# Sequence block with S5 scan, convolution and a 32-expert routed layer

A Trainium2 kernel in Tile, and a series of changes to it. Each change is traced through the code, then its result is given.

The kernel runs a modulated normalisation, S5 and convolution branches, an output projection, and a routed layer that sends each of 1024 tokens to two of 32 experts. `route` scatters token index, output row and gate weight into `tab_d`, which is loaded as `tbs`; each expert has up to eight blocks of 128 rows there, and `nbi` holds its block count. The expert loop loads weights into five `raw` slots, splits them into high and low parts with 14 slots each, gathers 128 token rows from `h2_d` by index, transposes and multiplies them on TensorE, and scatters the weighted rows into `y_d`. A second block runs under `tc.If(nb > 1)` from the buffer `xo`, and further blocks run after the loop under `nbx > 2`. Tile orders every read and write of a buffer and hands a slot on once the earlier tile's accesses are done; the `psm` pool holds two `tp`, four gate/up and two `y` buffers.

## The inputs

The reference program's inputs, by name, type and shape:

~~~text
x: float32 [1, 1024, 1024]
c: float32 [1, 1024]
ctx: float32 [1, 256, 1024]
c_ctx: float32 [1024]
w_ada: float32 [1, 1024, 6144]
b_ada: float32 [1, 6144]
w_in: float32 [1, 1024, 4096]
s5_log_dt_f: float32 [1, 32]
s5_a_re_f: float32 [1, 32, 64]
s5_a_im_f: float32 [1, 32, 64]
s5_b_re_f: float32 [1, 32, 64, 16]
s5_b_im_f: float32 [1, 32, 64, 16]
s5_c_re_f: float32 [1, 32, 16, 64]
s5_c_im_f: float32 [1, 32, 16, 64]
s5_log_dt_b: float32 [1, 32]
s5_a_re_b: float32 [1, 32, 64]
s5_a_im_b: float32 [1, 32, 64]
s5_b_re_b: float32 [1, 32, 64, 16]
s5_b_im_b: float32 [1, 32, 64, 16]
s5_c_re_b: float32 [1, 32, 16, 64]
s5_c_im_b: float32 [1, 32, 16, 64]
s5_d: float32 [1, 32, 16]
s5_w_glu_val: float32 [1, 512, 1024]
s5_w_glu_gate: float32 [1, 512, 1024]
conv_w: float32 [1, 3, 512]
conv_w_out: float32 [1, 512, 1024]
w_o: float32 [1, 1024, 1024]
ln1_g: float32 [1, 1024]
ln1_b: float32 [1, 1024]
router_w_group: float32 [1, 1024, 4]
router_b_group: float32 [1, 4]
router_w_expert: float32 [1, 1024, 32]
router_b_expert: float32 [1, 32]
exp_w_gate: float32 [1, 32, 1024, 512]
exp_w_up: float32 [1, 32, 1024, 512]
exp_w_down: float32 [1, 32, 512, 1024]
ln2_g: float32 [1, 1024]
ln2_b: float32 [1, 1024]
~~~

## The kernel

This version passes the check below. Parts that the changes do not touch are left out, as marked.

~~~python
import math
from contextlib import ExitStack
import concourse.bass as bass
import concourse.tile as tile
from concourse import mybir
from concourse.masks import make_identity
from concourse._compat import with_exitstack
F32 = mybir.dt.float32
F32R = mybir.dt.float32r
BF16 = mybir.dt.bfloat16
I32 = mybir.dt.int32
AF = mybir.ActivationFunctionType
ALU = mybir.AluOpType
AX = mybir.AxisListType
PSUM = bass.MemoryType.PSUM
DRAM = bass.MemoryType.DRAM
P = 128
T = 1024
D = 1024
NT = T // P
NK = D // P
NE = 32
FF = 512
NPAIR = 16
CH = 8
NJ = T // CH
NJC = 32
ALPHA = 2.0 ** 0.25
EPS = 1e-6
SLOTS = 128
NB = 8
SHIFT = 64.0
MAGIC = 12582912.0
# ... lines 34 to 41 left out
def block_kernel(ctx: ExitStack, tc: tile.TileContext, I, out):
    nc = tc.nc
    V, S, G, PE = nc.vector, nc.scalar, nc.gpsimd, nc.tensor
    def pool(stack, name, bufs=1, **kw):
        return stack.enter_context(tc.tile_pool(name=name, bufs=bufs, reuse_waits="tile", **kw))
# ... lines 47 to 49 left out
    def dram(name, shape, dtype=F32):
        return scratch.tile(shape, dtype, tag=name, name=name)
    def sb(pl, name, shape, dtype=F32, **kw):
        return pl.tile(shape, dtype, tag=kw.pop("tag", name), name=name, **kw)
    xs_d = dram("xs_d", [NT, P, D])
    x1_d = dram("x1_d", [NT, P, D])
    h2_d = dram("h2_d", [T, D])
    y_d = dram("y_d", [2 * T, D])
    sig_d = dram("sig_d", [16, P, T])
    w_d = dram("w_d", [2, 2 * NPAIR, P, 384])
    r_d = dram("r_d", [2, NPAIR, P, 4, P])
    k_d = dram("k_d", [2, NPAIR, 32, 272])
    tab_d = dram("tab_d", [SLOTS, NE * NB * 4], I32)
    vb_d = dram("vb_d", [4, P, T])
    mod_d = dram("mod_d", [4, D])
# ... lines 65 to 75 left out
    def split(hi, lo, src, eng=None):
        S.activation(hi, src, AF.Copy)
        (eng or V).tensor_tensor(lo, src, hi.bitcast(F32), op=ALU.subtract)
    def mm3(ps, a, b, first, last):
        PE.matmul(ps, a[0], b[0], start=first, stop=False)
        PE.matmul(ps, a[0], b[1], start=False, stop=False)
        PE.matmul(ps, a[1], b[0], start=False, stop=last)
    def ln_stats(pl, src):
        st = sb(pl, "st", [P, 2, 6])
        V.bn_stats(st[:, 0, :], src[:, 0:512])
        V.bn_stats(st[:, 1, :], src[:, 512:1024])
        mv = sb(pl, "mv", [P, 2])
        V.bn_aggr(mv, st)
        ve = sb(pl, "ve", [P, 1])
        V.tensor_scalar(ve, mv[:, 1:2], EPS, None, op0=ALU.add)
        rs = sb(pl, "rs", [P, 1])
        G.tensor_tensor(rs, ve, neghalf, op=ALU.pow)
        return mv[:, 0:1], rs
    mid = ExitStack()
    uj = sb(pool(mid, "uj"), "uj", [P, 32, CH, 16])
# ... lines 96 to 114 left out
    def prep_small(sp):
        sh = [P, 2, NPAIR]
        def t(name):
            return sb(sp, name, sh, bufs=1)
        sa = sb(sp, "sa", [P, 6, NPAIR], bufs=1)
        S.dma_start(sa, I["s5_a"])
# ... lines 121 to 123 left out
        dt, th, kk, mag, sn, cs, t1, t2 = (t(n) for n in ("dt", "th", "kk", "mag", "sn", "cs", "t1", "t2"))
        ki = sb(sp, "ki", sh, I32, bufs=1)
        def exp_to(o, x):
            V.tensor_scalar(x, x, 88.0, -87.0, op0=ALU.min, op1=ALU.max)
            V.tensor_scalar(kk, x, LOG2E, MAGIC, op0=ALU.mult, op1=ALU.add)
            V.tensor_scalar(kk, kk, MAGIC, None, op0=ALU.subtract)
            V.scalar_tensor_tensor(t1, kk, -LN2_HI, x, op0=ALU.mult, op1=ALU.add)
            V.scalar_tensor_tensor(t1, kk, -LN2_LO, t1, op0=ALU.mult, op1=ALU.add)
            V.tensor_scalar(ki, kk, 127.0, None, op0=ALU.add)
            V.tensor_scalar(ki, ki, 23, None, op0=ALU.logical_shift_left)
            V.tensor_scalar(o, t1, 1.0 / 5040, None, op0=ALU.mult)
            for n in (720, 120, 24, 6, 2, 1):
                V.scalar_tensor_tensor(o, o, 1.0 / n, t1, op0=ALU.add, op1=ALU.mult)
            V.scalar_tensor_tensor(o, o, 1.0, ki.bitcast(F32), op0=ALU.add, op1=ALU.mult)
# ... lines 138 to 149 left out
        for n in range(5, 0, -1):
            sg = -1.0 if n % 2 else 1.0
            V.scalar_tensor_tensor(sn, sn, sg / math.factorial(2 * n + 1), t2, op0=ALU.add, op1=ALU.mult)
            V.scalar_tensor_tensor(cs, cs, sg / math.factorial(2 * n), t2, op0=ALU.add, op1=ALU.mult)
# ... lines 154 to 191 left out
        b1 = sb(sp, "b1", [P, 2, NPAIR, 16], bufs=1)
        def bro(ap):
            return ap.unsqueeze(3).to_broadcast([P, 2, NPAIR, 16])
        bre, bim = sbm[:, 0:2], sbm[:, 2:4]
        V.tensor_tensor(bb[:, 0], bro(fr), bre, op=ALU.mult)
# ... lines 197 to 207 left out
    def ada_piece(n):
        w = sb(rawp, "raw", [P, NK, 256])
        ld(w, I["w_ada"][n])
        return w
    mt_ps = sb(ps1, "mt", [P, 16, 2])
    def mod_out(q):
        V.scalar_tensor_tensor(modT[:, q, :], mt_ps[:, q, :], 0.0 if q < 8 else 1.0,
                               bT[:, q:q + 1].to_broadcast([P, 2]), op0=ALU.add, op1=ALU.add)
    for x, n in enumerate((0, 4, 1, 5, 2, 6, 3, 7)):
        w = ada_piece(n)
        if x % 3 != 2:
# ... lines 219 to 223 left out
            for q in (2 * n, 2 * n + 1):
                PE.transpose(mt_ps[:, q, :], mrow[:, (q - 2 * n) * P:(q - 2 * n + 1) * P], ident[0:2, 0:2])
        else:
            acc = sb(lp, "acc", [P, 2, 256])
            for v in range(2):
# ... lines 229 to 240 left out
    def ln_tile(src, off, pos):
# ... lines 242 to 251 left out
        V.tensor_scalar(xn, xt, mu, rs, op0=ALU.subtract, op1=ALU.mult)
        which = 0 if pos is not None else 1
        for q in range(2):
            pt = sb(ps1, "tp", [P, 4, P], bufs=3)
# ... lines 256 to 264 left out
            V.tensor_copy(a, tm)
            (G if q else V).tensor_tensor(b, tm, a.bitcast(F32), op=ALU.subtract)
    CO = T - 2 * P
    for j in range(2):
# ... lines 269 to 307 left out
    def gemm_unit(u):
        w = sb(rawq, "raw", [P, NK, P])
        ld(w, I["w_r"][u])
        wh, wl = sb(wq, "wh", [P, NK, P], F32R), sb(wq, "wl", [P, NK, P], F32R)
        split(wh, wl, w, G)
        pg = [sb(ps2, f"g{n}", [P, 512], bufs=2) for n in range(2)]
        for n in range(2):
            for k in range(NK):
                mm3(pg[n], (wh[:, k, :], wl[:, k, :]), (hh[:, k, n * 512:(n + 1) * 512], hl[:, k, n * 512:(n + 1) * 512]),
                    k == 0, k == NK - 1)
        return pg
    def merge_unit(u):
        pg = gemm_unit(12 + u)
        for n in range(2):
            sg = sb(sgp, "sg", [P, 512])
            S.activation(sg, pg[n], AF.Sigmoid)
            S.dma_start(sig_d[u, :, n * 512:(n + 1) * 512], sg)
# ... lines 325 to 334 left out
    QN = 4
    full = [P, QN, CH, 16]
    def cmul(eng, n, q, tab, d, lo, a, b, c_, d_, op_re, op_im):
        sl = slice(QN * q, QN * q + QN)
        def pw(r):
            return tab[:, d, r, sl, lo:lo + CH].unsqueeze(3).to_broadcast(full)
        def mt(ap):
            return ap[:, sl].unsqueeze(2).to_broadcast(full)
        re, im, x, y = (sb(sp, f"c{n}{z}", full) for z in "rixy")
        eng.tensor_tensor(re, pw(0), mt(a), op=ALU.mult)
# ... lines 345 to 348 left out
        eng.tensor_tensor(im, im, y, op=op_im)
        return re, im
    def store(dst, hi, lo):
        for n, s_ in enumerate((hi, lo)):
            ld(dst(n), s_.bitcast(F32))
    def prep_v(q, d):
        tab, lo = (pd, 1) if d == 0 else (pa, 0)
        br, bi = bb[:, 0, d], bb[:, 1, d]
        vv = cmul(V, 0, q, tab, d, lo, br, bi, bi, br, ALU.subtract, ALU.add)
        for r in range(2):
            pt = sb(ps2, "t", [P, 4, P], bufs=4)
            for z in range(4):
                PE.transpose(pt[:, z, :], vv[r][:, z].rearrange("p a b -> p (a b)"), ident)
            svh, svl = sb(sp, "svh", [P, 8, 64], F32R, bufs=2), sb(sp, "svl", [P, 8, 64], F32R, bufs=2)
            split(svh, svl, pt.rearrange("p z (g n) -> p (z g) n", g=2))
            dr = (2 * d + r) * 64
            store(lambda n: w_d[n, 8 * q:8 * q + 8, :, dr:dr + 64].rearrange("g s n -> s g n"), svh, svl)
    def prep_r(q):
# ... lines 367 to 376 left out
        for z in range(QN):
            for n, (d, r) in enumerate(((0, 0), (0, 1), (1, 0), (1, 1))):
                PE.matmul(k0[:, z, :], bps[d][:, r, z, :], (scm[:, d] if r == 0 else ncim[:, d])[:, QN * q + z, :],
                          start=(n == 0), stop=(n == 3))
        dd = sb(sp, "dd", [32, QN, 16])
# ... lines 382 to 384 left out
        for d in range(2):
            tab, lo = (pa, 1) if d == 0 else (pd, 0)
            cr, ci, ni = scm[:, d], scm[:, 2 + d], ncim[:, d]
            rr = cmul(G if d else V, d, q, tab, d, lo, cr, ci, ni, cr, ALU.subtract, ALU.subtract)
            pk = sb(ps2, "t", [P, 4, P], bufs=4)
            for z in range(4):
                for r in range(2):
                    PE.matmul(pk[0:32, z, :], bps[d][:, r, z, :],
                              rr[r][:, z].rearrange("p a b -> p (a b)"), start=(r == 0), stop=(r == 1))
            dst = kk[:, :, 9:17, :] if d == 0 else kk[:, :, 0:8, :]
            S.activation(dst, pk[0:32].rearrange("p a (t c) -> p a t c", t=CH), AF.Copy)
            for r in range(2):
                rh, rl = (sb(sp, f"r{x}", [P, QN, P], F32R, bufs=2) for x in "hl")
                split(rh, rl, rr[r].rearrange("p q a b -> p q (a b)"), G if r else V)
                store(lambda n: r_d[n, sl, :, 2 * d + r, :].rearrange("q p t -> p q t"), rh, rl)
        kh, kl = (sb(sp, f"k{x}", [32, QN, 272], F32R) for x in "hl")
        split(kh, kl, kk.rearrange("p q t c -> p q (t c)"))
        store(lambda n: k_d[n, sl].rearrange("q p x -> p q x"), kh, kl)
    def prep_m():
        for s in range(CH):
            for n in range(2):
                ld(w_d[n, :, s * 16:(s + 1) * 16, 256:384],
                   k_d[n].rearrange("q (h c) x -> (q h) c x", h=2)[:, :, (8 - s) * 16:(16 - s) * 16])
# ... lines 408 to 417 left out
    def s5_in(pr):
# ... lines 419 to 444 left out
        for d in range(2):
            for src, dst, n in ((pv, vs, NJ), (pc, vc, NJC)):
                s_ = src[:, 2 * d:2 * d + 2, :]
                o_ = dst[:, 1:n + 1, :].rearrange("p j (d r q) -> p d r q j", d=2, r=2)[:, d, :, pr, :]
                if n == NJ:
                    S.activation(o_, s_ if d == 0 else s_[:, :, ::-1], AF.Copy)
                else:
                    V.tensor_copy(o_, s_ if d == 0 else s_[:, :, ::-1])
    def scan_step(buf, i):
        cur = buf[:, i, :].rearrange("p (d r q) -> p d r q", d=2, r=2)
        new = buf[:, i + 1, :].rearrange("p (d r q) -> p d r q", d=2, r=2)
        a = sb(s5w, "sa1", [P, 2, 2, NPAIR], bufs=2)
        b = sb(s5w, "sa2", [P, 2, 2, NPAIR], bufs=2)
        V.tensor_tensor(a, cur, ca, op=ALU.mult)
        V.tensor_tensor(b, cur[:, :, ::-1, :], cb, op=ALU.mult)
        V.tensor_tensor(new, new, a, op=ALU.add)
        V.tensor_tensor(new, new, b, op=ALU.add)
    def conv_unit(m):
# ... lines 463 to 473 left out
        L = T - P
        V.scalar_tensor_tensor(ac[:, P:T], v[:, 0:L], w0, ac[:, P:T], op0=ALU.mult, op1=ALU.add)
        V.scalar_tensor_tensor(ac[:, 0:L], v[:, P:T], w2, ac[:, 0:L], op0=ALU.mult, op1=ALU.add)
        def edge(t_, t0):
            return t_[:, t0 * P:(t0 + 1) * P].rearrange("p (r j) -> p r j", j=8)
        a0, a7, v0, v7 = edge(ac, 0), edge(ac, 7), edge(v, 0), edge(v, 7)
        V.scalar_tensor_tensor(a0[:, :, 1:8], v7[:, :, 0:7], w0, a0[:, :, 1:8], op0=ALU.mult, op1=ALU.add)
# ... lines 481 to 514 left out
    def readout(pr):
# ... lines 516 to 521 left out
        for d in range(2):
# ... lines 523 to 525 left out
            split(sh_[:, 2 * d:2 * d + 2], sl_[:, 2 * d:2 * d + 2], src, G)
        py = sb(ps2, "t", [P, 512], bufs=4)[:, 0:256]
        for dr in range(4):
            mm3(py, (sh_[:, dr, :], sl_[:, dr, :]), (r[:, 0, dr, :], r[:, 1, dr, :]), dr == 0, dr == 3)
        yv = uj[:, 2 * pr:2 * pr + 2].rearrange("p g s c -> p (g s c)")
        V.tensor_add(yv, yv, py)
    for m in range(4):
        conv_unit(m)
# ... lines 534 to 553 left out
    late = pool(ctx, "late")
    g2 = sb(late, "g2b", [P, D])
    lg = sb(late, "lg", [P, NT, 36])
    tbs = sb(late, "tbs", [P, NE, NB, 4], I32)
    nbi = sb(late, "nbi", [P, NE], I32)
    nbm = sb(late, "nbm", [P, 1], I32)
    mg = ExitStack()
    mgp = pool(mg, "mg")
# ... lines 562 to 566 left out
    ps4 = pool(ph4, "ps4", space=PSUM)
    fill = sb(gt, "fill", [P, NE * NB, 4], I32, bufs=1)
    G.memset(fill, -1)
    G.memset(fill[:, :, 2:4], 0)
# ... lines 571 to 609 left out
            V.tensor_mul(sgb, po, sgb)
            V.tensor_mul(sga, pv, sgm)
            V.tensor_add(sga, sga, sgb)
            split(mh[:, m, c], ml[:, m, c], sga)
        ada_rest(2 * m)
        ada_rest(2 * m + 1)
    ph4.close()
    yo.close()
    POOL_LO = ((1, 1), (3, 1), (4, 1), (5, 1))
    ph5 = ExitStack()
    op = pool(ph5, "wo", side="right")
    o2 = pool(ph5, "o2", 2, side="right")
    q1 = pool(ph5, "rq", side="right")
    ps5 = pool(ph5, "ps5", space=PSUM)
    woh, wol = sb(op, "woh", [P, NK, D], F32R), sb(op, "wol", [P, NK, D], F32R)
    for i in range(NK):
        w = sb(o2, "ow", [P, D])
        ld(w, I["w_o"][i])
        split(woh[:, i], wol[:, i], w, G if i % 2 else V)
    bc = {}
    for n, nm in enumerate(("g1", "sh2", "sc2")):
        bc[nm] = sb(op, nm, [P, D])
        ld(bc[nm], mod_d[n].partition_broadcast(P))
    V.tensor_scalar(bc["sc2"], bc["sc2"], 1.0, None, op0=ALU.add)
    ld(g2, mod_d[3].partition_broadcast(P))
    l1g, l1b = sb(op, "l1g", [P, D]), sb(op, "l1b", [P, D])
    ld(l1g, I["ln1_g"].partition_broadcast(P))
    ld(l1b, I["ln1_b"].partition_broadcast(P))
    rw = sb(op, "rw", [P, NK, 36])
    ld(rw, I["w_rt"])
    rb = sb(op, "rb", [P, 36])
    ld(rb, I["b_rt"].partition_broadcast(P))
    ii = sb(q1, "ii", [P, P], I32)
    G.iota(ii, [[1, P]], base=0, channel_multiplier=0)
    iota = sb(q1, "iota", [P, P])
    V.tensor_copy(iota, ii)
    i64 = sb(q1, "i64", [P, 8])
    V.tensor_scalar(i64, iota[:, 0:8], -SHIFT, None, op0=ALU.add)
    ent = sb(q1, "ent", [P, NT, 2, 4], I32)
    G.memset(ent, 0)
    G.iota(ent[:, :, :, 0], [[P, NT], [0, 2]], base=0, channel_multiplier=1)
    G.iota(ent[:, :, :, 1], [[P, NT], [T, 2]], base=0, channel_multiplier=1)
    pid = sb(q1, "pid", [P, 1], I32)
    G.iota(pid, [[0, 1]], base=0, channel_multiplier=1)
    pidf = sb(q1, "pidf", [P, 1])
    V.tensor_copy(pidf, pid)
    lt = sb(q1, "lt", [P, P], BF16)
    V.tensor_scalar(lt, iota, pidf, None, op0=ALU.is_gt)
    onb = sb(q1, "onb", [P, P], BF16)
    V.memset(onb, 1.0)
    mb = sb(q1, "mb", [P, NT, NE], BF16)
    slot = sb(q1, "slot", [P, NT, 2], I32)
    tab_rows = tab_d.rearrange("s (r f) -> (s r) f", f=4)
    def route(i0, n):
        def t(name, *w):
            full_ = sb(q1, name, [P, 4] + list(w))
            return full_[:, 0:n]
        def bro(ap, w):
            return ap.to_broadcast([P, n, w])
        def first_max(vals, w, mx, oh, tmp, idx):
            io = i64[:, 0:w].unsqueeze(1).to_broadcast([P, n, w])
            V.tensor_reduce(mx, vals, axis=AX.X, op=ALU.max)
            V.tensor_tensor(tmp, vals, bro(mx, w), op=ALU.is_equal)
            V.scalar_tensor_tensor(tmp, tmp, -SHIFT, io, op0=ALU.mult, op1=ALU.add)
            V.tensor_reduce(idx, tmp, axis=AX.X, op=ALU.min)
            V.tensor_scalar(idx, idx, SHIFT, None, op0=ALU.add)
            V.tensor_tensor(oh, io, bro(idx, w), op=ALU.is_equal)
        ts = slice(i0, i0 + n)
        gl, el = lg[:, ts, 0:4], lg[:, ts, 4:36]
        gm, gi, go, gt_ = t("gm", 1), t("gi", 1), t("go", 4), t("gt", 4)
        first_max(gl, 4, gm, go, gt_, gi)
        ge, gs = t("ge", 4), t("gs", 1)
        V.tensor_tensor(ge, gl, bro(gm, 4), op=ALU.subtract)
        S.activation(ge, ge, AF.Exp)
        es4, es = t("es4", 4, 8), t("es", 8)
        V.tensor_tensor(es4, el.rearrange("p n (g e) -> p n g e", g=4), go.unsqueeze(3).to_broadcast([P, n, 4, 8]), op=ALU.mult)
        V.tensor_reduce(es, es4.rearrange("p n g e -> p n e g"), axis=AX.X, op=ALU.add)
        em, ep, sm = t("em", 1), t("ep", 8), t("sm", 1)
        V.tensor_reduce(em, es, axis=AX.X, op=ALU.max)
        V.tensor_tensor(ep, es, bro(em, 8), op=ALU.subtract)
        S.activation(ep, ep, AF.Exp)
        V.tensor_reduce(gs, ge, axis=AX.X, op=ALU.add)
        V.reciprocal(gs, gs)
        V.tensor_reduce(sm, ep, axis=AX.X, op=ALU.add)
        V.reciprocal(sm, sm)
        V.tensor_tensor(ep, ep, bro(sm, 8), op=ALU.mult)
        m1, o1, m2, o2_, tmp, id2 = t("m1", 1), t("o1", 8), t("m2", 1), t("o2", 8), t("tmp", 8), t("id2", 2)
        first_max(ep, 8, m1, o1, tmp, id2[:, :, 0:1])
        e2 = t("e2", 8)
        V.scalar_tensor_tensor(e2, o1, -2.0, ep, op0=ALU.mult, op1=ALU.add)
        first_max(e2, 8, m2, o2_, tmp, id2[:, :, 1:2])
        k2 = t("k2", 2, 32)
        for x, o_ in enumerate((o1, o2_)):
            V.tensor_tensor(k2[:, :, x].rearrange("p n (g e) -> p n g e", g=4), go.unsqueeze(3).to_broadcast([P, n, 4, 8]),
                            o_.unsqueeze(2).to_broadcast([P, n, 4, 8]), op=ALU.mult)
        V.tensor_tensor(mb[:, ts], k2[:, :, 0], k2[:, :, 1], op=ALU.add)
        pr = sb(ps5, "rt", [P, NT, NE])
        for i in range(n):
            PE.matmul(pr[:, i, :], lt, mb[:, i0 + i, :], start=True, stop=(i0 + i == 0))
            for j in range(i0 + i):
                PE.matmul(pr[:, i, :], onb, mb[:, j, :], start=False, stop=(j == i0 + i - 1))
        ws = t("ws", 1)
        V.tensor_add(ws, m1, m2)
        V.reciprocal(ws, ws)
        V.tensor_mul(ws, ws, gs)
        wv = ent.bitcast(F32)
        for x, m_ in enumerate((m1, m2)):
            V.tensor_mul(wv[:, ts, x, 2:3], m_, ws)
        g64, bs, ps_, bk = t("g64", 1), t("bs", 2), t("ps", 2), t("bk", 2)
        V.tensor_scalar(g64, gi, 64.0, 72.0 * SHIFT, op0=ALU.mult, op1=ALU.add)
        V.scalar_tensor_tensor(bs, id2, 8.0, bro(g64, 2), op0=ALU.mult, op1=ALU.add)
        V.tensor_tensor(k2, k2, pr[:, 0:n].unsqueeze(2).to_broadcast([P, n, 2, NE]), op=ALU.mult)
        V.tensor_reduce(ps_, k2, axis=AX.X, op=ALU.add)
        V.tensor_scalar(bk, ps_, 1.0 / SLOTS, -63.5 / SLOTS, op0=ALU.mult, op1=ALU.add)
        V.tensor_scalar(bk, bk, MAGIC, None, op0=ALU.add)
        V.tensor_scalar(bk, bk, MAGIC, None, op0=ALU.subtract)
        V.scalar_tensor_tensor(bs, ps_, float(NE * NB), bs, op0=ALU.mult, op1=ALU.add)
        V.scalar_tensor_tensor(slot[:, ts], bk, 1.0 - SLOTS * NE * NB, bs, op0=ALU.mult, op1=ALU.add)
        for i in range(i0, i0 + n):
            for x in range(2):
                G.indirect_dma_start(out=tab_rows, out_offset=bass.IndirectOffsetOnAxis(ap=slot[:, i, x:x + 1], axis=0),
                                     in_=ent[:, i, x, :], in_offset=None, bounds_check=SLOTS * NE * NB - 1, oob_is_err=False)
    def affine(dst, src, mu, rs, gain, bias, eng):
        V.scalar_tensor_tensor(dst, src, mu, gain, op0=ALU.subtract, op1=ALU.mult)
        if eng is V:
            V.scalar_tensor_tensor(dst, dst, rs, bias, op0=ALU.mult, op1=ALU.add)
        else:
            S.activation(dst, dst, AF.Copy, scale=rs)
            G.tensor_tensor(dst, dst, bias, op=ALU.add)
    for i in range(NT):
        eng = G if i < NT - 1 else V
        xa = sb(o2, "xa", [P, D])
        ld(xa, xs_d[i])
        pm = [sb(ps5, f"pm{n}", [P, 512], bufs=2) for n in range(2)]
        for k in range(NK):
            for n in range(2):
                mm3(pm[n], (mh[:, k, i * P:(i + 1) * P], ml[:, k, i * P:(i + 1) * P]),
                    (woh[:, k, n * 512:(n + 1) * 512], wol[:, k, n * 512:(n + 1) * 512]), k == 0, k == NK - 1)
        tt = sb(o2, "tt", [P, D], bufs=1)
        for n in range(2):
            c = slice(n * 512, (n + 1) * 512)
            V.tensor_mul(tt[:, c], pm[n], bc["g1"][:, c])
            V.scalar_tensor_tensor(tt[:, c], xa[:, c], ALPHA, tt[:, c], op0=ALU.mult, op1=ALU.add)
        mu, rs = ln_stats(o2, tt)
        x1 = sb(o2, "x1", [P, D])
        affine(x1, tt, mu, rs, l1g, l1b, eng)
        ld(x1_d[i], x1)
        mu, rs = ln_stats(o2, x1)
        h2 = sb(o2, "h2", [P, D])
        affine(h2, x1, mu, rs, bc["sc2"], bc["sh2"], eng)
        ld(h2_d[i * P:(i + 1) * P, :], h2)
        ht = sb(o2, "ht", [P, NK, P], bufs=1)
        for q in range(2):
            pt = sb(ps5, "tp", [P, 4, P], bufs=2)
            for z in range(4):
                PE.transpose(pt[:, z, :], h2[:, (4 * q + z) * P:(4 * q + z + 1) * P], ident)
            S.activation(ht[:, 4 * q:4 * q + 4], pt, AF.Copy)
        pl = sb(ps5, "pl", [P, 36], bufs=1)
        for k in range(NK):
            PE.matmul(pl, ht[:, k, :], rw[:, k, :], start=(k == 0), stop=(k == NK - 1))
        V.tensor_add(lg[:, i, :], pl, rb)
        for a, n in ((0, 4), (4, 3), (7, 1)):
            if i == a + n - 1:
                route(a, n)
    pc = sb(ps5, "rt", [P, NT, NE])
    for i in range(NT):
        PE.matmul(pc[:, 0, :], onb, mb[:, i, :], start=(i == 0), stop=(i == NT - 1))
    V.tensor_scalar(nbi, pc[:, 0, :], 127.0, None, op0=ALU.add)
    V.tensor_scalar(nbi, nbi, 7, None, op0=ALU.logical_shift_right)
    V.tensor_reduce(nbm, nbi, axis=AX.X, op=ALU.max)
    ld(tbs.rearrange("p e b f -> p (e b f)"), tab_d)
    ph5.close()
    mg.close()
    mo = ExitStack()
    psm = pool(mo, "psm", space=PSUM)
    HB, RB = 14, 5
    raw = pool(mo, "mraw", RB)
    hip, lop = pool(mo, "mhi", HB), pool(mo, "mlo", HB)
    xgp = pool(mo, "xg")
    wk = pool(mo, "wk")
    xgs = [sb(xgp, f"xg{i}", [P, D]) for i in range(2)]
    xo = sb(xgp, "xo", [P, D])
    for x in xgs + [xo]:
        G.memset(x, 0.0)
    RAW, SP = {}, {}
    seq = [8 * (x % 4) + x // 4 for x in range(NE)]
    order = []
    for e in range(NE + 1):
        order += [(e, 0), (e, 1), (e - 1, 4), (e - 1, 5), (e, 2), (e, 3)]
    order = [x for x in order if 0 <= x[0] < NE]
    ahead = iter(order)
    def dma_w():
        x = next(ahead, None)
        if x is not None:
            RAW[x] = sb(raw, "raw", [P, 2048])
            ld(RAW[x], I["w_exp"][seq[x[0]], x[1]])
    def spl(e, i, parts=(0, 1), refill=True):
        if e >= NE:
            return
        for n in parts:
            a, b = sb(hip, "hi", [P, D], F32R), sb(lop, "lo", [P, D], F32R)
            split(a, b, RAW[e, i][:, n * D:(n + 1) * D], G if (i, n) in POOL_LO else V)
            SP[e, i, n] = (a, b)
        if 1 in parts:
            del RAW[e, i]
            if refill:
                dma_w()
    def piece(e, i, k, n):
        z, w = n * k // D, n * k % D
        return tuple(t_[:, w:w + n] for t_ in SP[e, i, z])
    def gather(xg, e, b):
        if e < NE:
            G.indirect_dma_start(out=xg, out_offset=None, in_=h2_d,
                                 in_offset=bass.IndirectOffsetOnAxis(ap=tbs[:, seq[e], b, 0:1], axis=0),
                                 bounds_check=T - 1, oob_is_err=False)
    def xhalf(xg, q, nm="x"):
        xh, xl = sb(wk, f"{nm}h{q}", [P, 4, P], F32R), sb(wk, f"{nm}l{q}", [P, 4, P], F32R)
        pt = sb(psm, "tp", [P, 4, P], bufs=2)
        for z in range(4):
            PE.transpose(pt[:, z, :], xg[:, (4 * q + z) * P:(4 * q + z + 1) * P], ident)
        split(xh, xl, pt)
        return xh, xl
    def part(e, q, o, xs, ps_):
        for z in range(4):
            mm3(ps_, (xs[0][:, z, :], xs[1][:, z, :]), piece(e, 2 * q + o, z, FF), q == 0 and z == 0, q == 1 and z == 3)
    def half(e, q, xs, pgu):
        for o in range(2):
            part(e, q, o, xs, pgu[o])
    def act(pgu, nm="sg"):
        sg = sb(wk, nm, [P, FF])
        S.activation(sg, pgu[0], AF.Silu)
        V.tensor_mul(sg, sg, pgu[1])
        return sg
    def hsplit(hf, nm="h"):
        a, b = sb(wk, nm + "h", [P, 4, P], F32R), sb(wk, nm + "l", [P, 4, P], F32R)
        pt = sb(psm, "tp", [P, 4, P], bufs=2)
        for k in range(4):
            PE.transpose(pt[:, k, :], hf[:, k * P:(k + 1) * P], ident)
        split(a, b, pt)
        return a, b
    def down(e, hs, py):
        for k in range(4):
            w = piece(e, 4 + k // 2, k % 2, D)
            for n in range(2):
                c = slice(n * 512, (n + 1) * 512)
                mm3(py[n], (hs[0][:, k, :], hs[1][:, k, :]), (w[0][:, c], w[1][:, c]), k == 0, k == 3)
    def emit(py, e, b):
        yt = sb(wk, "yt", [P, D])
        for n in range(2):
            c = slice(n * 512, (n + 1) * 512)
            V.scalar_tensor_tensor(yt[:, c], py[n], tbs[:, seq[e], b, 2:3].bitcast(F32), g2[:, c], op0=ALU.mult, op1=ALU.mult)
        G.indirect_dma_start(out=y_d, out_offset=bass.IndirectOffsetOnAxis(ap=tbs[:, seq[e], b, 1:2], axis=0),
                             in_=yt, in_offset=None, bounds_check=2 * T - 1, oob_is_err=False)
    def second(e):
        for q, xs in enumerate([xhalf(xo, q, "o") for q in range(2)]):
            half(e, q, xs, ybank)
        return act(ybank, "so")
    def third(e, sgo, banks):
        down(e, hsplit(sgo), banks)
        emit(banks, e, 1)
    def more(e):
        sh = sb(wk, "shift", [P, NB - 2, 4], I32)
        V.tensor_copy(sh, tbs[:, seq[e], 2:NB, :])
        V.tensor_copy(tbs[:, seq[e], 1:NB - 1, :], sh)
        gather(xo, e, 1)
        third(e, second(e), GU[0])
    def load_nb(e):
        return nc.values_load(nbi[0:1, seq[e]:seq[e] + 1] if e >= 0 else nbm[0:1, :], min_val=0, max_val=NB)
    GU = [[sb(psm, f"{x}{i}", [P, FF]) for x in "gu"] for i in range(2)]
    ybank = [sb(psm, f"y{n}", [P, 512]) for n in range(2)]
    ms = ExitStack()
    ms.enter_context(tc.manual_schedule())
    for i in range(RB):
        dma_w()
    gather(xgs[0], 0, 0)
    gather(xgs[1], 1, 0)
    nb = load_nb(0)
    with tc.If(nb > 1):
        gather(xo, 0, 1)
    spl(0, 0)
    XA = xhalf(xgs[0], 0)
    XB = xhalf(xgs[0], 1)
    spl(0, 1)
    half(0, 0, XA, GU[0])
    XA = xhalf(xgs[1], 0)
    gather(xgs[0], 2, 0)
    spl(0, 2)
    spl(0, 3)
    XL = []
    for e in range(NE):
        nxt = e + 1 < NE
        nb = load_nb(e)
        gu_, gn = GU[e % 2], GU[(e + 1) % 2]
        part(e, 1, 0, XB, gu_[0])
        if nxt and e:
            XA = xhalf(xgs[(e + 1) % 2], 0)
        part(e, 1, 1, XB, gu_[1])
        spl(e + 1, 0)
        with tc.If(nb > 1):
            sgo = second(e)
        sg = act(gu_)
        spl(e + 1, 1)
        if nxt:
            part(e + 1, 0, 0, XA, gn[0])
        hs = hsplit(sg)
        spl(e, 4)
        if nxt:
            XB = xhalf(xgs[(e + 1) % 2], 1)
            gather(xgs[(e + 1) % 2], e + 3, 0)
            part(e + 1, 0, 1, XA, gn[1])
        spl(e, 5)
        down(e, hs, ybank)
        spl(e + 1, 2)
        with tc.If(nb > 1):
            third(e, sgo, gu_)
        if nxt:
            nn = load_nb(e + 1)
            with tc.If(nn > 1):
                gather(xo, e + 1, 1)
        spl(e + 1, 3)
        emit(ybank, e, 0)
    nbx = load_nb(-1)
    with tc.If(nbx > 2):
        for e in range(NE):
            nb = load_nb(e)
            with tc.If(nb > 2):
                for i in range(6):
                    RAW[e, i] = sb(raw, "raw", [P, 2048])
                    ld(RAW[e, i], I["w_exp"][seq[e], i])
                    spl(e, i, refill=False)
                with tc.For_i(2, nb, 1):
                    more(e)
    for i in range(4):
        t_ = sb(raw, "raw", [P, 2, D])
        ld(t_, x1_d[2 * i:2 * i + 2].rearrange("t p d -> p t d"))
        XL.append(t_)
    ms.close()
    l2 = sb(raw, "raw", [P, 2, D])
    ld(l2[:, 0], I["ln2_g"].partition_broadcast(P))
    ld(l2[:, 1], I["ln2_b"].partition_broadcast(P))
    for i in range(NT):
        ys_ = [sb(pl_, nm, [P, D]) for pl_, nm in ((hip, "hi"), (lop, "lo"))]
        for n, y in enumerate(ys_):
            ld(y, y_d[n * T + i * P:n * T + (i + 1) * P, :])
        xa = XL[i // 2][:, i % 2]
        V.scalar_tensor_tensor(xa, xa, ALPHA, ys_[0], op0=ALU.mult, op1=ALU.add)
        V.tensor_add(xa, xa, ys_[1])
        mu, rs = ln_stats(wk, xa)
        affine(xa, xa, mu, rs, l2[:, 0], l2[:, 1], G if i % 2 == 0 and i < 6 else V)
        S.dma_start(out[i], xa)
    mo.close()
def _layout(inputs):
    import numpy as np
    f = {k: np.asarray(v) for k, v in inputs.items()}
    c = np.ascontiguousarray
    o = {}
    o["x"] = c(f["x"][0].reshape(NJ, CH, D).transpose(1, 0, 2))
    o["ctx"] = c(f["ctx"][0].reshape(NJC, CH, D).transpose(1, 0, 2).reshape(2, P, D))
    o["cvec"] = c(np.stack([f["c"][0].reshape(NK, P), f["c_ctx"].reshape(NK, P)], -1).transpose(1, 0, 2))
    o["w_ada"] = c(f["w_ada"][0].reshape(NK, P, 24, 256).transpose(2, 1, 0, 3))
    o["b_ada"] = c(f["b_ada"])
    o["b_adaT"] = c(f["b_ada"][0, :2048].reshape(16, P).T)
    w = f["w_in"][0]
    o["w_u"] = c(w[:, :512].reshape(2, 4, P, 512).transpose(0, 2, 1, 3))
    o["w_r"] = c(w[:, 512:].reshape(NK, P, 28, P).transpose(2, 1, 0, 3))
    def hn(a):
        return a.reshape((NPAIR, P) + a.shape[2:]).swapaxes(0, 1)
    a = []
    for nm in ("s5_a_re", "s5_a_im"):
        a += [hn(f[f"{nm}_{d}"][0]) for d in "fb"]
    a += [hn(np.repeat(f[f"s5_log_dt_{d}"][0][:, None], 64, 1)) for d in "fb"]
    o["s5_a"] = c(np.stack(a, 1))
    o["s5_b"] = c(np.stack([hn(f[f"s5_b_{r}_{d}"][0]) for r in ("re", "im") for d in "fb"], 1))
    o["s5_c"] = c(np.stack([hn(f[f"s5_c_{r}_{d}"][0].transpose(0, 2, 1)) for r in ("re", "im") for d in "fb"], 1))
    o["s5_d"] = c(f["s5_d"][0].reshape(NPAIR, 32).T)
    o["conv_w"] = c(f["conv_w"][0].reshape(3, 4, P).transpose(2, 0, 1))
    for n, k in (("w_val", "s5_w_glu_val"), ("w_gate", "s5_w_glu_gate"), ("w_cout", "conv_w_out")):
        o[n] = c(f[k][0].reshape(4, P, NK, P).transpose(2, 1, 0, 3))
    o["w_o"] = c(f["w_o"][0].reshape(NK, P, D))
    for n in ("ln1_g", "ln1_b", "ln2_g", "ln2_b"):
        o[n] = c(f[n][0])
    o["w_rt"] = c(np.concatenate([f["router_w_group"][0], f["router_w_expert"][0]], 1).reshape(NK, P, 36).transpose(1, 0, 2))
    o["b_rt"] = c(np.concatenate([f["router_b_group"][0], f["router_b_expert"][0]]))
    ex = np.empty((NE, 6, P, 2048), f["exp_w_gate"].dtype)
    for x, n in enumerate(("exp_w_gate", "exp_w_up")):
        ex[:, x:4:2] = f[n][0].reshape(NE, 2, 4, P, FF).transpose(0, 1, 3, 2, 4).reshape(NE, 2, P, 2048)
    ex[:, 4:6] = f["exp_w_down"][0].reshape(NE, 2, 2, P, D).transpose(0, 1, 3, 2, 4).reshape(NE, 2, P, 2048)
    o["w_exp"] = ex
    q = D // 4
    omega = (1.0 / (np.float32(10000.0) ** (np.arange(q, dtype=np.float32) / np.float32(q)))).astype(np.float32)
    r = np.arange(16, dtype=np.float32)[:, None] * omega
    cl = np.arange(64, dtype=np.float32)[:, None] * omega
    o["posr"] = c(np.repeat(np.concatenate([np.sin(r), np.cos(r)], -1), 8, 0))
    o["cemb"] = np.concatenate([np.sin(cl), np.cos(cl)], -1)
    sel = np.zeros((64, CH, NJ), np.float32)
    for s in range(CH):
        sel[8 * (np.arange(NJ) % 8) + s, s, np.arange(NJ)] = 1.0
    o["sel"] = sel
    o["eye"] = np.concatenate([np.eye(16, dtype=np.float32)] * 2)
    return o
def _build(nc, arrays):
    I = {n: nc.dram_tensor(f"in_{n}", a.shape, mybir.dt.from_np(a.dtype), kind="ExternalInput").ap()
         for n, a in arrays.items()}
    out = nc.dram_tensor("out_0", (NT, P, D), F32, kind="ExternalOutput").ap()
    with tile.TileContext(nc) as tc:
        block_kernel(tc, I, out)
def kernel(**inputs):
    import numpy as np
    import concourse.bacc as _bacc
    from concourse.bass_utils import run_bass_kernel_spmd as _run
    arrays = _layout(inputs)
    nc = _bacc.Bacc("TRN2", target_bir_lowering=False, num_devices=1)
    _build(nc, arrays)
    r = _run(nc, [{f"in_{n}": a for n, a in arrays.items()}], core_ids=[0])
    o = r.results[0]["out_0"]
    return np.ascontiguousarray(o.transpose(1, 0, 2)).reshape(1, T, D)
~~~

## The check

Each version is built for the chip and then run in the instruction-level simulator with its race detector on. The run must end, and the outputs must be finite and agree with the reference within bounds. A version can fail by a data race (a PSUM bank conflict among them), a semaphore race, a deadlock, NaN or inf, wrong values, a read of memory that it has not written, or a refusal by the build. The simulator fills memory that was never written with NaN and refuses most reads of bytes that still belong to an earlier tile. Tile gives a tile its slot at its first write; tiles of one tag take their slots in the order in which the code first writes them, while other ready work may be reordered; a deadlock over slots is found when the kernel is built.

## Change 1, to the kernel above

~~~diff
--- before.py
+++ after.py
@@ -802,7 +802,7 @@
         x = next(ahead, None)
         if x is not None:
             RAW[x] = sb(raw, "raw", [P, 2048])
-            ld(RAW[x], I["w_exp"][seq[x[0]], x[1]])
+            ld(RAW[x], I["w_exp"][x[0], x[1]])
     def spl(e, i, parts=(0, 1), refill=True):
         if e >= NE:
             return
~~~

The change makes `dma_w` fetch the weights stored at index `x[0]` of `w_exp` instead of index `seq[x[0]]`, and leaves every other use of `seq` as it was. Two things are to be checked: whether the weights in `RAW[e, i]` belong to the expert whose rows `gather` and `emit` select through `tbs`, and whether the reload under `nbx > 2` uses the same expert numbering as `dma_w`.

`_layout` fills `ex` from the expert arrays in their own order, so row `k` of `w_exp` is expert `k`. `route` builds a table row from eight times the expert within its group plus 64 times the group, so `tbs[:, k]` also belongs to expert `k`. The changed `dma_w` puts `I["w_exp"][x[0], x[1]]` into `RAW[x]`, which is expert `e` at position `e`, and `spl` and `piece` keep that key. `gather` and `emit` still read `tbs[:, seq[e], b, ...]`. From `8 * (x % 4) + x // 4`, `seq[1]` is 8 and `seq[4]` is 1; only positions 0 and 31 map to themselves. At the other 30 positions the rows of expert `seq[e]` meet the matrices of expert `e`.

The reload under `nbx > 2` still reads `I["w_exp"][seq[e], i]`, which agrees with `tbs[:, seq[e], ...]` in `more` but not with `dma_w`. It serves only blocks from the third on. First and second blocks of 30 experts are therefore multiplied by foreign weights, scattered into `y_d` and added into `out`.

Verdict: it gives wrong values.

Result: the version gave wrong values.

~~~text
output 0 (1, 1024, 1024): relative error 4.869e-01 (under 2e-2 is asked for); farthest at (0, 659, 643): -24.595643997192383 for 25.445388793945312
~~~

## Change 2, to the kernel above

~~~diff
--- before.py
+++ after.py
@@ -802,7 +802,7 @@
         x = next(ahead, None)
         if x is not None:
             RAW[x] = sb(raw, "raw", [P, 2048])
-            ld(RAW[x], I["w_exp"][seq[x[0]], x[1]])
+            ld(RAW[x], I["w_exp"][x[0], x[1]])
     def spl(e, i, parts=(0, 1), refill=True):
         if e >= NE:
             return
@@ -820,7 +820,7 @@
     def gather(xg, e, b):
         if e < NE:
             G.indirect_dma_start(out=xg, out_offset=None, in_=h2_d,
-                                 in_offset=bass.IndirectOffsetOnAxis(ap=tbs[:, seq[e], b, 0:1], axis=0),
+                                 in_offset=bass.IndirectOffsetOnAxis(ap=tbs[:, e, b, 0:1], axis=0),
                                  bounds_check=T - 1, oob_is_err=False)
     def xhalf(xg, q, nm="x"):
         xh, xl = sb(wk, f"{nm}h{q}", [P, 4, P], F32R), sb(wk, f"{nm}l{q}", [P, 4, P], F32R)
@@ -857,8 +857,8 @@
         yt = sb(wk, "yt", [P, D])
         for n in range(2):
             c = slice(n * 512, (n + 1) * 512)
-            V.scalar_tensor_tensor(yt[:, c], py[n], tbs[:, seq[e], b, 2:3].bitcast(F32), g2[:, c], op0=ALU.mult, op1=ALU.mult)
-        G.indirect_dma_start(out=y_d, out_offset=bass.IndirectOffsetOnAxis(ap=tbs[:, seq[e], b, 1:2], axis=0),
+            V.scalar_tensor_tensor(yt[:, c], py[n], tbs[:, e, b, 2:3].bitcast(F32), g2[:, c], op0=ALU.mult, op1=ALU.mult)
+        G.indirect_dma_start(out=y_d, out_offset=bass.IndirectOffsetOnAxis(ap=tbs[:, e, b, 1:2], axis=0),
                              in_=yt, in_offset=None, bounds_check=2 * T - 1, oob_is_err=False)
     def second(e):
         for q, xs in enumerate([xhalf(xo, q, "o") for q in range(2)]):
@@ -869,12 +869,12 @@
         emit(banks, e, 1)
     def more(e):
         sh = sb(wk, "shift", [P, NB - 2, 4], I32)
-        V.tensor_copy(sh, tbs[:, seq[e], 2:NB, :])
-        V.tensor_copy(tbs[:, seq[e], 1:NB - 1, :], sh)
+        V.tensor_copy(sh, tbs[:, e, 2:NB, :])
+        V.tensor_copy(tbs[:, e, 1:NB - 1, :], sh)
         gather(xo, e, 1)
         third(e, second(e), GU[0])
-    def load_nb(e):
-        return nc.values_load(nbi[0:1, seq[e]:seq[e] + 1] if e >= 0 else nbm[0:1, :], min_val=0, max_val=NB)
+    def load_nb(ap):
+        return nc.values_load(ap, min_val=0, max_val=NB)
     GU = [[sb(psm, f"{x}{i}", [P, FF]) for x in "gu"] for i in range(2)]
     ybank = [sb(psm, f"y{n}", [P, 512]) for n in range(2)]
     ms = ExitStack()
@@ -883,9 +883,7 @@
         dma_w()
     gather(xgs[0], 0, 0)
     gather(xgs[1], 1, 0)
-    nb = load_nb(0)
-    with tc.If(nb > 1):
-        gather(xo, 0, 1)
+    gather(xo, 0, 1)
     spl(0, 0)
     XA = xhalf(xgs[0], 0)
     XB = xhalf(xgs[0], 1)
@@ -898,16 +896,14 @@
     XL = []
     for e in range(NE):
         nxt = e + 1 < NE
-        nb = load_nb(e)
+        nb = load_nb(nbi[0:1, e:e + 1])
         gu_, gn = GU[e % 2], GU[(e + 1) % 2]
-        part(e, 1, 0, XB, gu_[0])
-        if nxt and e:
-            XA = xhalf(xgs[(e + 1) % 2], 0)
-        part(e, 1, 1, XB, gu_[1])
+        half(e, 1, XB, gu_)
         spl(e + 1, 0)
         with tc.If(nb > 1):
             sgo = second(e)
         sg = act(gu_)
+        gather(xo, e + 1, 1)
         spl(e + 1, 1)
         if nxt:
             part(e + 1, 0, 0, XA, gn[0])
@@ -919,23 +915,21 @@
             part(e + 1, 0, 1, XA, gn[1])
         spl(e, 5)
         down(e, hs, ybank)
+        if e + 2 < NE:
+            XA = xhalf(xgs[e % 2], 0)
         spl(e + 1, 2)
         with tc.If(nb > 1):
             third(e, sgo, gu_)
-        if nxt:
-            nn = load_nb(e + 1)
-            with tc.If(nn > 1):
-                gather(xo, e + 1, 1)
+        emit(ybank, e, 0)
         spl(e + 1, 3)
-        emit(ybank, e, 0)
-    nbx = load_nb(-1)
+    nbx = load_nb(nbm[0:1, :])
     with tc.If(nbx > 2):
         for e in range(NE):
-            nb = load_nb(e)
+            nb = load_nb(nbi[0:1, e:e + 1])
             with tc.If(nb > 2):
                 for i in range(6):
                     RAW[e, i] = sb(raw, "raw", [P, 2048])
-                    ld(RAW[e, i], I["w_exp"][seq[e], i])
+                    ld(RAW[e, i], I["w_exp"][e, i])
                     spl(e, i, refill=False)
                 with tc.For_i(2, nb, 1):
                     more(e)
~~~

The change indexes experts directly by `e`, gathers `xo` unconditionally after `act`, moves the first-half `xhalf` for expert `e + 2` behind `down`, and emits before `spl(e + 1, 3)`. Two things are to be checked: whether `xo` holds expert `e`'s second-block rows whenever `second(e)` reads it, and whether every read of the old `XA` precedes the new `xhalf` that takes its slots.

Before the loop, `gather(xo, 0, 1)` fills `xo` for expert 0. In iteration `e`, `second(e)` reads `xo` under `tc.If(nb > 1)`, and `gather(xo, e + 1, 1)` stands behind it; `third(e, sgo, gu_)` works from `sgo`. The only write between `second(e)` and `second(e + 1)` is thus the gather for `e + 1`, and Tile holds it behind the earlier reads and before the later ones. Where an expert has at most one block, nothing reads `xo`, and `oob_is_err=False` tolerates indices out of range. Weights, `tbs` rows and `nbi` counts all go by `e`.

`xh0` and `xl0` have one slot each in `wk`. The old `XA` is read by `part(e + 1, 0, 0, XA, gn[0])` and `part(e + 1, 0, 1, XA, gn[1])`, both in front of `down`; the new `xhalf` stands behind it, so the slots come free. Its source `xgs[e % 2]` was gathered for `e + 2` in iteration `e - 1`, or by `gather(xgs[0], 2, 0)`. `emit(ybank, e, 0)` still precedes `second(e + 1)`, the next writer of `ybank`.

Verdict: it passes the check.

Result: the version passed the check.

## Change 3, on top of change 2

~~~diff
--- before.py
+++ after.py
@@ -792,7 +792,6 @@
     for x in xgs + [xo]:
         G.memset(x, 0.0)
     RAW, SP = {}, {}
-    seq = [8 * (x % 4) + x // 4 for x in range(NE)]
     order = []
     for e in range(NE + 1):
         order += [(e, 0), (e, 1), (e - 1, 4), (e - 1, 5), (e, 2), (e, 3)]
@@ -903,7 +902,6 @@
         with tc.If(nb > 1):
             sgo = second(e)
         sg = act(gu_)
-        gather(xo, e + 1, 1)
         spl(e + 1, 1)
         if nxt:
             part(e + 1, 0, 0, XA, gn[0])
~~~

The change deletes the `seq` list and removes the `gather(xo, e + 1, 1)` that followed `act` in the expert loop. Two things are to be checked: whether no remaining line reads the name `seq`, and whether `xo` holds the second-block rows of expert `e` each time `second(e)` runs inside the loop.

In the version it starts from, `dma_w` reads `I["w_exp"][x[0], x[1]]`, while `gather`, `emit` and `more` index `tbs` by `e`. The loops pass `nbi[0:1, e:e + 1]` to `load_nb`, and the reload reads `I["w_exp"][e, i]`. No line looks up `seq`, so deleting the list leaves no name unresolved.

`xo` was written by the `G.memset`, by `gather(xo, 0, 1)` before the loop, by the gather after `act`, and by `more` after the loop. With the third of these gone, nothing inside the expert loop writes `xo`. `second(e)` still transposes it through `xhalf(xo, q, "o")` whenever `nb > 1`, that is, for each expert with more than 128 rows.

For `e` from 1 to 31 it finds expert 0's second block there, or zeros on partitions that gather left alone. `emit(banks, e, 1)` weights the product by `tbs[:, e, 1, 2:3]` and scatters it to the rows in `tbs[:, e, 1, 1:2]`, which belong to expert `e`'s own tokens. Those rows of `y_d`, and of `out`, are computed from the wrong inputs.

Verdict: it gives wrong values.

Result: the version gave wrong values.

~~~text
output 0 (1, 1024, 1024): relative error 1.430e-01 (under 2e-2 is asked for); farthest at (0, 998, 643): -25.93083953857422 for 8.833714485168457
~~~
